# A change to a kernel

A Trainium2 kernel in raw Bass. Each change is traced through the code before it is run; then its result is given, and at the end why.

## The inputs

From the reference program:

~~~python
D_MODEL = 2048
BATCH = 1
SEQ = 256
DEPTH = 2
GRID_W = 64
D_MIX = D_MODEL
N_MIXERS = 4
D_GROUP = D_MIX // N_MIXERS
HEAD_DIM = 64
N_NA_HEADS = D_GROUP // HEAD_DIM
N_RET_HEADS = D_GROUP // HEAD_DIM
N_FFT_GROUPS = 4
FFT_GROUP_DIM = D_GROUP // N_FFT_GROUPS
NA_KH_MAX = 8
NA_KW = 16
RET_CHUNK = 128
CONV_WIDTH = 31
ROPE_BASE = 10000.0
EPS = 1e-6
N_IN_PIECES = 13
D_IN = N_IN_PIECES * D_GROUP
CTX_LEN = 256
N_MIXERS_2 = 2
N_POOL_LAYERS = (DEPTH + N_MIXERS_2 - 1) // N_MIXERS_2
N_MLA_LAYERS = DEPTH // N_MIXERS_2
POOL_WIDTH = D_MODEL
POOL_GROUPS = 4
POOL_GROUP_DIM = POOL_WIDTH // POOL_GROUPS
POOL_WINDOWS = (2, 4, 8, 16)
MLA_HEADS = 16
Q_LORA_RANK = 512
KV_LORA_RANK = 512
QK_NOPE_DIM = 128
QK_ROPE_DIM = 64
V_HEAD_DIM = 128
MLA_WIDTH = MLA_HEADS * V_HEAD_DIM
MLA_IN_WIDTH = Q_LORA_RANK + KV_LORA_RANK + QK_ROPE_DIM + MLA_WIDTH
MLA_SCALE = (QK_NOPE_DIM + QK_ROPE_DIM) ** -0.5
Q_BLOCK = 128
NORM_EPS = 1e-6
_drawn_inputs = setup_inputs
def setup_inputs(seed=0):
    out = dict(first_inputs(seed))
    for name, value in second_inputs(seed + 1).items():
        if name != "x":
            out[name + "_2"] = value
    return out
def setup_inputs(seed=0):
    import zlib
    import numpy as np
    out = dict(_drawn_inputs(seed))
    spreads = {}
    factors = {'norm_g': 8.0,
     'b_ada': 5.537,
     'na_rel_bias': 8.0,
     'conv_b': 8.0,
     'conv_ln_g': 8.0,
     'conv_ln_b': 8.0,
     'final_g': 29.602,
     'ada_b_2': 11.691,
     'pool_b_grp_2': 42.521,
     'mla_q_norm_2': 10.513,
     'post_norm_2': 3.232,
     'pool_scale_2': 4.172,
     'mla_kv_norm_2': 3.258}
    for name, (base, spread) in spreads.items():
        noise = np.random.default_rng([zlib.crc32(name.encode()), seed]).standard_normal(out[name].shape)
        drawn = base * np.exp(spread * noise) if base else spread * noise
        out[name] = __import__('jax').numpy.asarray(drawn.astype(out[name].dtype))
    for name, factor in factors.items():
        out[name] = (out[name] * factor).astype(out[name].dtype)
    return out
~~~

## The kernel

This version passes the check below. Parts that the changes do not touch are left out, as marked.

~~~python
import math
from contextlib import ExitStack
import numpy as np
import concourse.bass as bass
from concourse import mybir
F32 = mybir.dt.float32
F32R = mybir.dt.float32r
BF16 = mybir.dt.bfloat16
ALU = mybir.AluOpType
ACT = mybir.ActivationFunctionType
MUL, ADD, SUB, MAX = ALU.mult, ALU.add, ALU.subtract, ALU.max
SCHEDULE, OUT = {}, {}
UK, UQ, UV = [None, (2, 3), (1, 3), (1, 3)], [None, (2, 4), (2, 4), (2, 4)], [(2, 4), (2, 4), (2, 4), (2, 4)]
MO = [(1, 2), (1, 2), (1, 2, 2), None]
D = 2048
EPS = 1e-6
KB = 1024
F_X, F_G, NA_Q, NA_K, NA_V, NA_G, R_Q, R_K, R_V, R_G, CV_A, CV_B, CV_G = range(13)
# ... lines 19 to 26 left out
C_ONE, C_EPS, C_EDGE, C_ID, C_BLK, C_RR, C_RA, C_DFT, NCST = 0, 128, 132, 196, 324, 452, 580, 708, 964
T_ROT, T_EXP, T_POS, T_AX, NTAB = 0, 512, 1280, 2304, 2816
def plan():
    def t(key, l, col, n=4):
        return [(key, l, col + i * 128) for i in range(n)]
    def w(key, l, col, ks=range(4)):
        return [(key, l, k, col) for k in ks]
    u = []
    for l in range(2):
# ... lines 36 to 42 left out
            u += w("win", 1, NA_V * 512)
        u += t("win_t", l, F_G * 512) + [("fft", l, 0, 0)] + t("win_t", l, R_Q * 512) + t("win_t", l, R_K * 512)
        if l:
            u += w("win", 1, R_V * 512)
        u += t("win_t", l, NA_G * 512) + t("win_t", l, R_G * 512) + [("pw", l, 0, 0)] + t("win_t", l, CV_G * 512)
# ... lines 48 to 54 stand in the diff
    for g in range(4):
        if g == 0:
            u += [("uqn", 0, 0, 0), ("uqr", 0, 0, 0), ("uqr", 1, 0, 0), ("uk", 0, 0, 0)]
        else:
            u += [("uk", g, 0, 0), ("uqn", g, 0, 0)]
# ... lines 60 to 62 left out
class Queue:
    def __init__(self, sem):
        self.sem, self.ops, self.signals = sem, [], set()
# ... lines 66 to 77 left out
    def last(self):
        return (self, len(self.ops) - 1)
    def count(self):
        self.value = {i: n + 1 for n, i in enumerate(sorted(self.signals))}
    def emit(self, e):
        seen = {}
        for i, (fn, waits) in enumerate(self.ops):
# ... lines 85 to 94 left out
class Slot:
    def __init__(self, sem):
        self.sem, self.n = sem, 0
class Core:
    NRAW, NHI = 6, 3
    def __init__(self, nc, ctx, io):
        self.nc, self.ctx, self.io = nc, ctx, io
        sem = lambda n: ctx.enter_context(nc.semaphore(n))
        self.T, self.A, self.V, self.P, self.S = (Queue(sem("q_" + n)) for n in ("pe", "act", "dve", "pool", "sp"))
# ... lines 104 to 106 left out
        self.bank = {b: [] for b in range(8)}
# ... lines 108 to 118 left out
        end = self.o_ms + 2048
# ... lines 120 to 125 left out
        self.raw_r = [self.sb(o, [128, 2048], F32R) for o in places[:self.NRAW]]
        self.hi = [self.sb(self.o_hi + i * 8 * KB, [128, 2048], F32R) for i in range(self.NHI)]
        self.act_r = self.sb(self.o_a, [128, 2, 2, 16, 256], F32R)
        self.act_f = self.sb(self.o_a, [128, 2, 2, 16, 256])
        self.t_act = [[None] * 16, [None] * 16]
# ... lines 131 to 137 left out
        self.wc = self.sb(self.o_wc, [128, 384])
        self.wcn = 0
        self.row = self.sb(self.o_ms, [128, 512])
        self.ps = [ctx.enter_context(nc.psum_tensor(f"ps{i}", [128, 512], F32)) for i in range(8)]
        self.ident = self.cst[:, C_ID:C_ID + 128]
# ... lines 143 to 149 stand in the diff
        base, end = next(r for r in self.regions if r[0] <= off < r[1])
        if (base, dtype) not in self.views:
            width = (end - base) // (2 if dtype == BF16 else 4)
            self.views[base, dtype] = self.nc.alloc_sbuf_tensor_at(f"m{len(self.views)}", [128, width], dtype, offset=16512 + base)
        size, n = 2 if dtype == BF16 else 4, math.prod(shape[1:])
        a = (off - base) // size
        assert off + n * size <= end
# ... lines 157 to 177 left out
    def col(self, i, n=1):
        return self.wc[:, i:i + n]
    def vcol(self, name, i, n=1):
        return self.vec[:, VEC[name] + i:VEC[name] + i + n]
    def half(self, b, h):
        return self.ps[b][:, h * 256:h * 256 + 256]
    def dma(self, dst, src, slot, *w):
        if slot not in self.slots:
            self.slots[slot] = Slot(self.ctx.enter_context(self.nc.semaphore("d_" + slot)))
# ... lines 187 to 192 left out
    def act(self, dst, src, f, *w, **kw):
        want = self.TABLES.get(f, self.table)
        if want != self.table:
            self.table = want
            self.A.add(lambda e: e.preload_act_table_set(want), ())
        return self.A.add(lambda e: e.activation(dst, src, f, **kw), w)
    def copy(self, dst, src, *w, **kw):
        return self.act(dst, src, ACT.Copy, *w, **kw)
    def tt(self, dst, a, b, op, *w, q=None):
        return (q or self.V).add(lambda e: e.tensor_tensor(dst, a, b, op), w)
# ... lines 203 to 216 left out
    def mm(self, dst, l, r, start, stop, *w):
        return self.T.add(lambda e: e.matmul(dst, l, r, start=start, stop=stop), w)
# ... lines 219 to 233 left out
    def rstd(self, dst, src, scale, *w, eps=C_EPS):
        t = self.act(dst, src, ACT.Ln, *w, scale=scale, bias=self.cst[:, eps:eps + 1])
        return self.act(dst, dst, ACT.Exp, t, scale=-0.5), t
# ... lines 237 to 240 left out
    def h_low(self, h, kt, m, t):
        lo = self.stt(self.act_r[:, h, 1, kt, :], self.act_f[:, h, 1, kt, :], m.col("shift", kt), self.act_r[:, h, 0, kt, :].bitcast(F32),
                      ADD, SUB, t)
        self.t_act[h][kt] = lo
    def form_h(self, h, src, m, rs, *w):
        t1, t2 = {}, {}
        for n in range(18):
            if n < 16:
                x, t = src(n)
                t1[n] = self.h_scale(h, n, x, m, rs, t, *w)
                t2[n] = self.h_high(h, n, m, t1[n])
            if n >= 2:
                self.h_low(h, n - 2, m, t2[n - 2])
        return t1[15]
    def unit(self, key, pe, post=None, src=None, width=2048, ticks=None):
        if key is not None:
# ... lines 257 to 265 stand in the diff
            for kt in range(16):
                t = self.mm3(self.ps[b][:, off:off + n], Hk[:, kt, :], Lk[:, kt, :], rhs(0, kt), rhs(1, kt), kt == 0,
                             kt == 15, True, toks(kt), *([tok, self.bank[b] if free else None] if kt == 0 else []))
                if kt == 15:
                    done(t)
                if kt % 8 == 7:
                    yield t
        return pe
    def pe_tw(self, banks, n, rhs, toks, k0, first, last, done):
        def pe(H, L, tok):
            Hk, Lk = (x[:, :].rearrange("p (k n) -> p k n", k=4) for x in (H, L))
            for kt in range(4):
                for nb in range(4):
                    w = [toks(k0 + kt)]
                    if kt == 0:
                        w += [tok, self.bank[banks[nb]] if first else None]
# ... lines 282 to 290 left out
        def pe(H, L, tok):
            Hk, Lk = (x[:, :].rearrange("p (k n) -> p k n", k=4) for x in (H, L))
            for nb, (b, off) in enumerate(places):
                c = slice(nb * 128, nb * 128 + 128)
                for kt in range(4):
                    t = self.mm3(self.ps[b][:, off:off + n], Hk[:, kt, c], Lk[:, kt, c], rhs(0, kt), rhs(1, kt), kt == 0,
                                 kt == 3, True, toks(kt), tok, self.bank[b] if kt == 0 and off == 0 else None)
                done(nb, t)
                yield t
        return pe
    def pe_kf(self, banks, lhs, toks, k0, first, last, done):
        def pe(H, L, tok):
            Hk, Lk = (x[:, :].rearrange("p (k n) -> p k n", k=4) for x in (H, L))
            for kt in range(4):
                for blk, b in enumerate(banks):
                    t = self.mm3(self.ps[b][:, :], Hk[:, kt, :], Lk[:, kt, :], lhs(0, k0 + kt, blk), lhs(1, k0 + kt, blk),
                                 first and kt == 0, last and kt == 3, False, toks(k0 + kt), tok,
                                 self.bank[b] if first and kt == 0 else None)
                    if last and kt == 3:
                        done(blk, t)
                if kt % 2:
                    yield t
        return pe
    def pe_k4(self, banks, lhs, toks, done):
        def pe(H, L, tok):
            Hk, Lk = (x[:, :].rearrange("p (k n) -> p k n", k=4) for x in (H, L))
            for blk, b in enumerate(banks):
                for kt in range(4):
                    t = self.mm3(self.ps[b][:, :], Hk[:, kt, :], Lk[:, kt, :], lhs(0, kt, blk), lhs(1, kt, blk),
                                 kt == 0, kt == 3, False, toks(kt), tok, self.bank[b] if kt == 0 else None)
                done(blk, t)
                yield t
        return pe
    def ada_batch(self, whats, pairs, done=None, interleave=False):
        order = [(w, i) for i in range(16) for w in whats] if interleave else [(w, i) for w in whats for i in range(16)]
        jobs = []
# ... lines 327 to 349 left out
        a.tok = t
        if a.done:
            a.done()
    def run(self):
# ... lines 354 to 358 left out
        ring, holds = list(range(self.NRAW)), self.holds
# ... lines 360 to 390 left out
        state.update(high=0, low=0, ada=0)
        def ahead(m):
            last = min(m + 2, len(self.units) - 1)
# ... lines 394 to 398 left out
            before = None
            while before != tuple(state.values()):
                before = tuple(state.values())
                fetch()
                while state["high"] <= last and self.units[state["high"]].loaded:
# ... lines 404 to 410 left out
                    modulation()
        def lanes(m, phase):
            for lane in self.lanes:
                if lane[0] <= m and lane[2] in (None, phase):
# ... lines 415 to 450 stand in the diff
class Mod:
    def __init__(self, k, bias, l, norm, post=None):
        self.k, self.bias, self.norm = k, VEC[bias] + l * 48, VEC[norm] + l * 16
        self.post = None if post is None else VEC[post] + l * 16
        self.at = {"shift": k.cols(16), "gs": k.cols(16), "gate": k.cols(16)}
        self.t = {"shift": None, "gs": None, "gate": None}
    def col(self, what, i):
        return self.k.col(self.at[what] + i)
    def done(self, *what):
        assert None not in [self.t[x] for x in what]
        return [self.t[x] for x in what]
    def finish(self, what, a=0, b=16):
        k, v = self.k, self.k.vec
        o = k.wc[:, self.at[what] + a:self.at[what] + b]
        n = self.bias + {"shift": 0, "gs": 16, "gate": 32}[what]
        t = k.tt(o, o, v[:, n + a:n + b], ADD, k.V.last(), k.t_vec)
# ... lines 467 to 471 left out
def log_sigmoid(k):
    x = k.vcol("logits", 0, 32)
    k.lg = k.cols(32)
    tmp = k.sb(k.o_ms + KB, [128, 5, 32])
# ... lines 476 to 490 left out
class Layer:
    def __init__(self, k, l, mod):
        self.k, self.l, self.mod = k, l, mod
        self.tok, self.have, self.bank_busy = {}, {}, {6: False}
        self.x, self.acc, self.sq_read, self.n_sq = [None] * 16, {}, {}, 0
        k_ = k
        self.X4 = lambda nb: k_.sb(k_.Z(nb // 4), [128, 4, 256])[:, nb % 4, :]
        self.build()
# ... lines 499 to 512 left out
    def build(self):
        k, l = self.k, self.l
        self.begin = len(k.units)
# ... lines 516 to 542 left out
        last = self.piece("cv_g", CV_G, "O3", k.O(3), ACT.Silu)
        post = last.post
# ... lines 545 to 551 left out
        last.post = h_done
        self.out_wide()
        self.out_narrow()
        self.end = len(k.units) - 1
# ... lines 556 to 560 left out
    def next_banks(self, n):
        r = [(self.bank_n + i) % 4 for i in range(n)]
        self.bank_n = (self.bank_n + n) % 4
        return r
    def first_pieces(self):
        k, tok = self.k, self.tok
        bb = {NA_V: (0, 1), F_X: (2, 3), R_V: (4, 5)}
# ... lines 568 to 581 left out
        def post():
            self.evict_values("na_v", NA_V, bb[NA_V], "O3", k.O(3))
            self.evict_values("f_x", F_X, bb[F_X], "Z8", k.Z(8))
            w = k.take("Z0")
            for nb in range(2):
                t = k.copy(k.sb(k.Z(0), [128, 4, 256])[:, nb, :], k.half(6 + nb, 0), tok[CV_A, nb], w)
                k.bank[6 + nb] = [t]
            self.have["cv_a"] = [t]
            self.evict_values("r_v", R_V, bb[R_V], "O7", k.O(7))
# ... lines 591 to 601 left out
    def values(self, name, p, mem, off):
        k, bb = self.k, self.next_banks(2)
        for kq in range(4):
            u = k.unit(("win", self.l, kq, p * 512),
                       k.pe_kf(bb, self.h_lhs, self.h_tok, kq * 4, kq == 0, kq == 3, lambda blk, t: self.tok.__setitem__((p, blk), t)))
        u.post = lambda: self.evict_values(name, p, bb, mem, off)
    def wide_t(self, name, p, mem, off):
        k, bb = self.k, self.next_banks(4)
# ... lines 610 to 612 left out
        def post():
            w = k.take(mem)
            self.have[name] = []
            for nb, b in enumerate(bb):
                t = k.copy(k.sb(off, [128, 4, 256])[:, nb, :], k.half(b, 0), self.tok[p, nb], w)
                k.bank[b] = [t]
                self.have[name].append(t)
        u.post = post
    def piece(self, name, p, mem, off, f=ACT.Copy, nbs=range(4), **kw):
        k = self.k
        for nb in nbs:
# ... lines 624 to 628 left out
                def post(b=b, nb=nb):
                    w = k.take(mem) if nb == 1 else []
                    if nb == 1:
                        self.have[name] = []
                    t = k.act(k.sb(off, [128, 2, 512])[:, nb // 2, :], k.ps[b][:, :], f, self.tok[p, nb], w, **kw)
                    k.bank[b] = [t]
                    self.have[name].append(t)
# ... lines 636 to 641 left out
        halves = [[k.act_r[:, 1, s, 4 * m + 2 * i:4 * m + 2 * i + 2, :].rearrange("p a b -> p (a b)") for s in range(2)] for i in range(2)]
# ... lines 643 to 652 left out
        k, bb = self.k, self.next_banks(2)
        tok = {}
        def post():
            w = k.take(f"O{4 + m}")
            g = k.sb(gate_off, [128, 2, 512])
            t = self.o_out(m, [k.ps[b][:, :] for b in bb], [g[:, i, :] for i in range(2)], tok[1], tok[3], self.have[gate], w)
            for i in range(2):
                k.bank[bb[i]] = [t[i]]
            k.give([tok[3]], *mems)
        k.unit(key, k.pe_t4([(bb[0], 0), (bb[0], 256), (bb[1], 0), (bb[1], 256)], 256, lambda s, kt: src[s][:, kt, :], toks, tok.__setitem__), post)
    def pointwise(self):
        k, bb = self.k, self.next_banks(2)
        tok = {}
        def post():
            w = k.take("Z2")
            f = k.sb(k.Z(2), [128, 2, 512])
            self.have["pw"] = []
            for i in range(2):
                t = k.copy(f[:, i, :], k.ps[bb[i]][:, :], tok[2 * i + 1], w)
                k.bank[bb[i]] = [t]
                self.have["pw"].append(t)
            k.give([tok[3]], "Z0", "Z1")
        k.unit(("pw", self.l, 0, 0), k.pe_t4([(bb[0], 0), (bb[0], 256), (bb[1], 0), (bb[1], 256)], 256,
                                             lambda s, kt: self.s[s][:, kt, :], lambda kt: self.have["s"], tok.__setitem__), post)
    def conv(self):
        k, l = self.k, self.l
        a, g = k.sb(k.Z(0), [128, 4, 256]), k.sb(k.Z(3), [128, 4, 256])
        yield from self.wait_for("cv_b")
# ... lines 681 to 685 left out
        acc = a
# ... lines 687 to 704 left out
        sq = k.sb(k.Z(1), [128, 4, 256])
# ... lines 706 to 721 left out
        tr, tl = k.rstd(r[:, :], k.half(b, 1), 1.0 / 512, tm, w)
        k.bank[b] = [tl]
# ... lines 724 to 739 left out
    def fourier(self):
# ... lines 741 to 743 left out
        yield from self.wait_for("f_x")
# ... lines 745 to 772 left out
    def attention(self):
        k, l = self.k, self.l
        yield from self.wait_for("na_q", "na_k", "na_v")
# ... lines 776 to 791 left out
        done = []
# ... lines 793 to 851 left out
    def retention(self):
        k, l = self.k, self.l
        yield from self.wait_for("r_q", "r_k", "r_v")
        rq, rk, tmp, v = k.sb(k.Z(5), [128, 4, 256]), k.sb(k.Z(6), [128, 4, 256]), k.sb(k.Z(7), [128, 4, 256]), k.sb(k.O(7), [128, 2, 512])
# ... lines 856 to 858 left out
        o, sq, rr = k.sb(k.O(6), [128, 2, 512]), k.sb(k.O(2), [128, 2, 512]), k.sb(k.Z(7), [128, 2, 512])
# ... lines 860 to 889 left out
        t_raw, t_sq = [], []
# ... lines 891 to 937 left out
    def gates(self):
# ... lines 939 to 941 left out
        yield from self.wait_for("o_na", "na_g")
        yield 0
        k.give(self.o_out(M_NA, two(k.sb(k.O(1), [128, 2, 512])), two(g), self.have["o_na"], self.have["na_g"], k.take("O5")), "Z3")
        yield from self.wait_for("o_r", "r_g")
# ... lines 946 to 951 left out
        src = k.io["x"] if self.l == 0 else k.xs
        self.t_x = [k.dma(k.sb(k.Z(c), [128, 1024])[:, :], src[:, c * 1024:c * 1024 + 1024], f"x{c}", k.take(f"Z{c}"), k.t_spill) for c in range(4)]
# ... lines 954 to 958 left out
    def square(self, nb, w, scaled=False):
# ... lines 960 to 962 left out
        sq = k.sb(k.Z(4) + i * 2 * KB, [128, 512])
# ... lines 964 to 974 left out
        for nb in nbs:
            yield from self.squares_of(nb)
    def squares_of(self, nb):
        k, done = self.k, []
# ... lines 979 to 984 left out
        for n, (i, sq, t) in enumerate(done):
# ... lines 986 to 995 left out
        k, tok, n_sums = self.k, [], 1 + self.l
# ... lines 997 to 1006 left out
        k, tok = self.k, self.tok
        banks = self.next_banks(4)
        def post():
            for nb in range(4):
                self.residual(nb, k.half(banks[nb], 0), tok["out", nb])
                k.bank[banks[nb]] = [self.x[nb]]
            k.lanes.append([0, self.squares(0, 2), None])
# ... lines 1014 to 1016 left out
        u.post = post
    def out_narrow(self):
        k, tok = self.k, self.tok
        for nb in range(4, 16):
# ... lines 1021 to 1024 left out
                def post(b=b, nb=nb):
                    for n in (nb - 1, nb):
                        self.residual(n, k.half(b, n % 2), tok["out", nb])
                    k.bank[b] = [self.x[nb]]
                    if nb < 15:
                        k.lanes.append([0, self.squares(nb - 1), None])
# ... lines 1031 to 1037 left out
def start(k, mod):
    t = k.dma(k.crow[0][:, :], k.io["crows"][0:1, :].to_broadcast([128, D]), "row0")
    t_x = [k.dma(x_flat(k, c), dram_chunk(k.io["x"], c), f"x{c}", k.take(f"Z{c}")) for c in range(4)]
# ... lines 1041 to 1051 left out
    t_r, tl = k.rstd(k.row[:, 0:256], k.half(7, 0), 1.0 / D, t_q[3])
    k.bank[7] = [tl]
# ... lines 1054 to 1065 left out
        u.with_high = lambda: t2.append(k.h_high(0, j, mod, t1))
        u.with_low = lambda: k.h_low(0, j, mod, t2[0])
    jobs = k.ada_batch(["shift", "gs"], [(0, mod)], interleave=True)
# ... lines 1069 to 1071 left out
        k.jobs[j] = jobs[2 * j:2 * j + 2]
# ... lines 1073 to 1075 left out
        for _ in range(8):
# ... lines 1077 to 1079 left out
def layer_to_layer(k, a, b):
    t = a.sum_squares()
    k.give(t, "Z4", "Z5")
    t_r, tl = k.rstd(k.row[:, 0:256], k.half(6, 0), 1.0 / D, t, k.t_row)
    k.bank[6] = [tl]
    w = k.take("h")
    k.t_row = k.form_h(0, lambda kt: (a.X4(kt), a.x[kt]), b.mod, k.row[:, 0:256], t_r, b.mod.done("shift", "gs"), w)
# ... lines 1087 to 1092 left out
    k.t_act[1] = [None] * 16
def context_h(k, mod):
    while any(k.mem.get(n) is None for n in ("h", "Z6", "Z7", "Z8", "Z9")):
# ... lines 1096 to 1098 left out
    k.t_act[0] = [None] * 16
    for _ in range(4):
        yield
    tmp = [k.act_f[:, 0, 1, 8 + 4 * i:12 + 4 * i, :] for i in range(2)]
# ... lines 1103 to 1116 left out
    t_r, tl = k.rstd(r, k.half(7, 0), 1.0 / D, t, k.t_row)
    k.bank[7] = [tl]
    while None in (mod.t["gs"], mod.t["shift"]):
        yield
    def free(c, t):
        k.t_row = t
        k.give([t], f"Z{6 + c}")
    yield from spread_h(k, 0, lambda kt: x_chunk(k, 6 + kt // 4)[:, kt % 4, :], mod, r, free, t_r, mod.done("shift", "gs"), w, tl)
def spread_h(k, h, src, mod, r, free, *w):
    t1, t2 = {}, {}
    for c in range(5):
        yield 0
        for kt in range(4 * c, 4 * c + 4):
            if kt >= 4:
                k.h_low(h, kt - 4, mod, t2[kt - 4])
        if c < 4:
            for kt in range(4 * c, 4 * c + 4):
                t1[kt] = k.h_scale(h, kt, src(kt), mod, r, *w)
            free(c, t1[kt])
            yield 1
            for kt in range(4 * c, 4 * c + 4):
# ... lines 1138 to 1143 stand in the diff
    t2, _ = k.rstd(rb, rb, 1.0 / D, t1, eps=C_EPS + 1)
    t_r, tl = k.rstd(ra, k.half(6, 0), 1.0 / D, t, t1)
    k.bank[6], k.bank[7] = [tl], [t1]
    th = k.form_h(1, lambda kt: (a.X4(kt), a.x[kt]), mod, rb, t2, mod.done("shift", "gs"), a.tok["out", 15])
    k.t_spill = []
    for c in range(4):
        x = x_chunk(k, c)[:, :, :]
        k.t_row = k.tt(x, x, ra.unsqueeze(1).to_broadcast([128, 4, 256]), MUL, th)
        k.t_spill.append(k.dma(dram_chunk(k.xs, c), x_flat(k, c), f"xs{c}", k.t_row))
        k.give([k.t_spill[c]], f"Z{c}")
    k.give(t + [k.t_row], "Z4", "Z5")
class PoolLayer:
    def __init__(self, k, lat, ctx):
        self.k, self.lat, self.ctx = k, lat, ctx
        self.tok, self.t_u, self.t_p, self.t_grp, self.t_sg, self.t_y, self.t_win = {}, {}, {}, {}, {}, {}, {}
# ... lines 1159 to 1162 left out
        self.pl = k.sb(k.Z(2), [128, 4, 2, 256], F32R)
        self.plf = k.sb(k.Z(2), [128, 4, 2, 256])
        self.sg = k.sb(k.Z(4), [128, 4, 512])
        self.y2 = k.sb(k.Z(0), [128, 2, 16, 256])
        self.sq = [k.sb(k.Z(8) + i * 2 * KB, [128, 512]) for i in range(2)]
        self.acc = k.sb(k.Z(9), [128, 512])
# ... lines 1169 to 1173 left out
        assert None not in t
        return t
    def next_banks(self, n):
        r = [(self.bank_n + i) % 8 for i in range(n)]
        self.bank_n = (self.bank_n + n) % 8
        return r
    def note(self, *key):
        return lambda t: self.tok.__setitem__(key, t)
    def wide(self, key, post):
        k, bb = self.k, self.next_banks(4)
        for kq in range(4):
            u = k.unit((key, 0, kq, 0), k.pe_tw(bb, 512, self.rhs, self.act_tok, kq * 4, kq == 0, kq == 3,
                                                lambda nb, t: self.tok.__setitem__((key, nb), t)))
        def all_four():
            for nb in range(4):
                post(nb, bb[nb], self.tok[key, nb])
        u.post = all_four
    def narrow(self, key, col, blocks, post):
        k = self.k
        for nb in blocks:
# ... lines 1194 to 1208 stand in the diff
                                             lambda kt, g=g: self.t_p[g, kt], lambda nb, t, g=g: self.tok.__setitem__(("p", g, nb), t)),
                   lambda g=g, bb=bb: self.evict_p(g, bb), ticks=(1, 2, 3, 4) if g == 3 else None)
# ... lines 1211 to 1217 stand in the diff
        if g == 0 and nb == 0:
            self.w_up = k.take("Z6", "Z7", "Z8", "Z9")
            self.t_pad = [k.P.add(lambda e, a=a: e.memset(self.up[:, :, :, a:a + 8], 0.0), self.w_up) for a in (0, 264)]
        self.t_u[g, nb] = k.copy(self.up[:, nb, :, 8:264], k.ps[b][:, :].rearrange("p (s t) -> p s t", s=2), t, self.w_up,
                                 self.t_win.get((g - 1, nb)))
        k.bank[b] = [self.t_u[g, nb]]
    def evict_g(self, g, nb, b, t):
# ... lines 1225 to 1227 left out
        self.t_sg[g, nb] = k.act(self.sg[:, nb, :], k.ps[b][:, :], ACT.Silu, t, self.t_y.get(g - 1), self.w_sg)
        k.bank[b] = [self.t_sg[g, nb]]
        self.w_y = t
    def windows(self):
        k = self.k
        for g in range(4):
            width, left = 2 << g, 1 << g
# ... lines 1235 to 1258 left out
    def evict_p(self, g, bb):
# ... lines 1260 to 1262 left out
        for nb in range(4):
            sg = self.sg[:, nb, :]
            if g < 3:
                dst, y, gate = sg, k.ps[bb[nb]][:, :], sg
            else:
                dst, y, gate = k.act_f[:, :, 1, 12 + nb, :], k.ps[bb[nb]][:, :].rearrange("p (h t) -> p h t", h=2), sg.rearrange("p (h t) -> p h t", h=2)
# ... lines 1269 to 1278 left out
    def halves(self, kt, t):
        k = self.k
        f, hi, lo, s = k.act_f[:, :, 1, kt, :], k.act_r[:, :, 0, kt, :], k.act_r[:, :, 1, kt, :], k.vcol("pool_scale_2", kt)
        t = k.copy(hi, f, t, self.w_y, scale=s)
        k.t_act[0][kt] = k.t_act[1][kt] = k.stt(lo, f, s, hi.bitcast(F32), MUL, SUB, t)
    def reload(self):
        k = self.k
        k.t_act[0], k.t_act[1] = [None] * 16, [None] * 16
        t = {}
        for g in range(3):
            for h in range(2):
                t[g, h] = k.dma(k.act_f[:, h, 1, 4 * g:4 * g + 4, :], k.ys[g].rearrange("p (n h t) -> p h n t", n=4, h=2)[:, h, :, :],
                                f"yl{2 * g + h}", self.t_y[g], self.w_y)
        for g in range(3):
# ... lines 1293 to 1321 stand in the diff
                        t_used[i - 2] if i > 1 else st["row0"], k.t_spill[c] if h else None)
    def begin():
        st["row0"] = k.take("row0")
        fetch(0)
# ... lines 1326 to 1344 stand in the diff
        r = k.sb(k.Z(9) + 2 * KB + h * KB, [128, 256])
# ... lines 1346 to 1389 stand in the diff
        self.k, self.lat = k, lat
        self.tok, self.bank_n = {}, 0
        o, flat = k.o_a, lambda off: k.sb(off, [128, 4, 256])
        self.gT = k.sb(k.Z(4), [128, 16, 256])
        self.ol = k.sb(k.Z(4), [128, 16, 256], F32R)
        self.cq = [k.sb(k.Z(9), [128, 4, 256], F32R), k.sb(k.Z(8), [128, 4, 256], F32R), flat(k.Z(8))]
        self.ckv = [k.sb(k.Z(2), [128, 4, 512], F32R), k.sb(k.Z(0), [128, 4, 512], F32R), k.sb(k.Z(0), [128, 4, 512])]
        self.sq = {256: flat(k.o_row), 512: k.sb(k.o_row, [128, 4, 512])}
# ... lines 1398 to 1403 left out
        self.kr32, self.tmp = k.sb(k.o_row + 4 * KB, [128, 512]), k.sb(k.o_row + 6 * KB, [128, 2, 256])
        self.pr = [k.sb(o + 48 * KB + i * 4 * KB, [128, 2, 512]) for i in range(2)]
        self.pt = [flat(o + 56 * KB + i * 4 * KB) for i in range(2)]
        self.y2 = k.sb(k.Z(0), [128, 16, 256])
# ... lines 1408 to 1423 left out
    def banks(self, n):
# ... lines 1425 to 1427 left out
    def note(self, *key):
        return lambda t: self.tok.__setitem__(key, t)
    def note4(self, *key):
        return lambda nb, t: self.tok.__setitem__(key + (nb,), t)
    def build(self):
        k = self.k
        self.begin = len(k.units)
        def gate(first, dst, y, t):
# ... lines 1436 to 1438 left out
        bb = self.banks(4)
# ... lines 1440 to 1445 left out
        u.post = wide_gate
# ... lines 1447 to 1481 left out
        for nb in range(4):
# ... lines 1483 to 1485 left out
        k.unit(("kr", 0, 0), k.pe_tn(b_kr, 0, 512, self.all_rhs, self.all_tok, True, self.note("kr")), lambda: self.rotary_keys(b_kr))
        for g in range(4):
            self.group(g)
        k.lanes.append([self.begin, self.attention(), None])
        bo = self.banks(4)
        for kc in range(4):
            u = k.unit(("mout", 0, kc, 0), k.pe_tw(bo, 256, self.o_rhs, self.o_tok, kc * 4, kc == 0, kc == 3, self.note4("o")),
                       ticks=MO[kc])
        def wide_out():
            for nb in range(4):
                self.evict_o(nb, k.half(bo[nb], 0), bo[nb], nb)
        u.post = wide_out
        for nb in range(4, 16):
            if nb % 2 == 0:
                b = (4, 5, 0, 1, 2, 3)[nb // 2 - 2]
            u = k.unit(("mout_t", 0, nb * 128), k.pe_tn(b, nb % 2 * 256, 256, self.o_rhs, self.o_tok, nb % 2 == 0, self.note("o", nb)))
# ... lines 1502 to 1508 stand in the diff
        yield 1
        t = self.tok[name, "sq"] = k.mm(k.ps[b][:, 0:n], k.ones, self.sq[n][:, 0, :], True, True, t_sq, k.bank[b])
        yield 0
        t_r, tl = k.rstd(row, k.ps[b][:, 0:n], 1.0 / 512, t, k.t_row)
        k.bank[b] = [tl]
        ts = []
        for i in range(5):
            if i < 4:
                k.t_row = k.stt(c[2][:, i, :], c[2][:, i, :], k.vcol(norm, i), row, MUL, MUL, t_r, t_in)
                ts.append(k.copy(c[0][:, i, :], c[2][:, i, :], k.t_row, w))
            if i:
                self.tok[name, "ready", i - 1] = k.tt(c[1][:, i - 1, :], c[2][:, i - 1, :], c[0][:, i - 1, :].bitcast(F32), SUB, ts[i - 1])
    def rotary_keys(self, b):
        k = self.k
        self.w_h = [self.tok["kr",]]
        t1 = k.copy(self.kr32[:, :], k.ps[b][:, :], self.tok["kr",], self.tok["ckv", "sq"])
        k.bank[b] = [t1]
        k.t_tab = k.dma(k.tab[:, :], k.io["tab"][:, T_AX:T_AX + 512], "tab", k.t_tab_used)
        def turn():
            lat, tmp = self.kr32[:, 256:512], self.tmp[:, 0, :]
# ... lines 1529 to 1537 left out
    def group(self, g):
# ... lines 1539 to 1547 left out
        def keys(nb, t):
# ... lines 1549 to 1568 left out
        def values(blk, t):
            self.t_v[g, blk] = k.copy(self.v[g % 2][:, blk, :], k.ps[bv[blk]][:, :], t, self.w_h, self.t_o[4 * g - 5] if g > 1 else None)
            k.bank[bv[blk]] = [self.t_v[g, blk]]
            self.tok["v", g, blk] = t
        k.unit(("uv", g, 0, 0), k.pe_k4(bv, ckv_lhs, t_kv, values), ticks=UV[g])
    def rotary_queries(self, r, places, two, cq_rhs, t_q):
        k, br = self.k, self.banks(2)
        def rope():
# ... lines 1577 to 1580 left out
            def turn():
# ... lines 1582 to 1595 left out
                halves = (slice(0, 64), slice(64, 128))
# ... lines 1597 to 1605 left out
    def attention(self):
        k = self.k
        st = k.cols(16)
# ... lines 1609 to 1669 left out
    def evict_o(self, nb, y, b, last):
# ... lines 1671 to 1675 left out
        acc = k.sb(k.Z(9) + 2 * KB, [128, 256])
# ... lines 1677 to 1685 left out
        self.t_y2[nb] = k.copy(self.y2[:, nb, :], y, w, self.lat.done("gate"), scale=self.lat.col("gate", nb))
        k.bank[b] = [self.t_y2[nb]]
    def finish(self):
        k = self.k
        acc, sq = k.sb(k.Z(9) + 2 * KB, [128, 256]), k.sb(k.Z(9) + KB, [128, 256])
        k.mm(k.half(6, 0), k.ones, acc[:, :], True, False, self.t_acc, k.bank[6])
        t = k.mm(k.half(6, 0), k.ones, sq[:, :], False, True, self.t_sq15)
        t_r, _ = k.rstd(k.row[:, 0:256], k.half(6, 0), 1.0 / D, t, k.t_row)
        done = []
# ... lines 1695 to 1700 left out
def program(nc, io):
    ctx = ExitStack()
    with ctx:
# ... lines 1704 to 1706 left out
        pl, pc, ml, mc = (Mod(k, "ada_b_2", i, "pre_norm_2", "post_norm_2") for i in (0, 0, 1, 1))
        start(k, l0m)
        l0 = Layer(k, 0, l0m)
        l1 = Layer(k, 1, l1m)
        pool = PoolLayer(k, pl, pc)
        mla = MlaLayer(k, ml)
        def done(*mods):
            def f(what):
                w = k.V.last()
                for m in mods:
                    m.finish(what)
                return w
            return f
# ... lines 1720 to 1729 left out
        def mla_ss(what):
            w = done(ml, mc)(what)
            if what == "gs":
# ... lines 1733 to 1736 left out
        k.spread(k.ada_batch(["gate"], [(0, l0m)], done(l0m)), 16, 33, "g0")
        k.spread(k.ada_batch(["shift", "gs"], [(0, l1m)], done(l1m)), 34, l0.end - 2, "s1")
        k.spread(k.ada_batch(["gate"], [(0, l1m)], gate1), l1.begin + 3, l1.begin + 15, "g1")
        k.spread(k.ada_batch(["shift", "gs"], [(1, pl), (0, pc)], done(pl, pc)), l1.begin + 18, l1.begin + 62, "sp")
        k.spread(k.ada_batch(["gate"], [(1, pl), (0, pc)], done(pl, pc)), pool.begin + 3, pool.begin + 16, "gp")
        k.spread(k.ada_batch(["shift", "gs"], [(1, ml), (0, mc)], mla_ss), pool.begin + 17, pool.begin + 44, "sm")
        k.spread(k.ada_batch(["gate"], [(1, ml)], mla_gate), mla.begin + 3, mla.begin + 22, "gm")
# ... lines 1744 to 1751 stand in the diff
        queues = (k.T, k.A, k.V, k.P, k.S)
        for q in queues:
            q.count()
        b = ctx.enter_context(nc.Block())
        @b.tensor
        def _(e):
            k.T.emit(e)
        @b.scalar
        def _(e):
            k.A.emit(e)
        @b.vector
        def _(e):
            k.V.emit(e)
        @b.gpsimd
        def _(e):
            k.P.emit(e)
        @b.sync
        def _(e):
# ... lines 1770 to 1798 left out
    tok = np.arange(256)
# ... lines 1800 to 1817 left out
def arrays(x):
    x = {n: np.asarray(a) for n, a in x.items()}
    col = lambda a: a.reshape(-1, 128).T
# ... lines 1821 to 1833 left out
    first = np.clip(q - 8, 0, 48)
# ... lines 1835 to 1857 left out
    keys = plan()
    wm = np.empty((len(keys), 128, 2048), np.float32)
    for i, key in enumerate(keys):
        wm[i] = block(key)
    first = w_in[0].reshape(16, 128, 13, 512)
# ... lines 1863 to 1873 left out
def kernel(**inputs):
# ... lines 1875 to 1878 left out
    io = {n[3:]: nc.dram_tensor(n, a.shape, F32, kind="ExternalInput").ap() for n, a in host.items()}
    io["out"] = nc.dram_tensor("out_0_dram", (128, 4096), F32, kind="ExternalOutput").ap()
# ... lines 1881 to 1883 left out
~~~

## The check

Each version is built for the chip and then run in the instruction-level simulator with its race detector on. The run must end, and the outputs must be finite and agree with the reference within bounds. A version can fail by a data race, a semaphore race, a deadlock, NaN or inf, wrong values, a read of memory that it has not written, or a refusal by the build. The simulator fills memory that was never written with NaN and refuses most reads of bytes that still belong to an earlier tile.

## Change 1, to the kernel above

~~~diff
--- before.py
+++ after.py
@@ -48,7 +48,7 @@
         u += w("wout", l, 0, (M_NA, M_FFT, M_CV, M_RET))
         u += t("wout_t", l, 512, 12)
     for g in range(4):
-        u += t("pin_t", 0, g * 512) if g else w("pin", 0, 0)
+        u += t("pin_t", 0, g * 512)
         u += t("pin_t", 0, 2048 + g * 512) + [("grp", g, 0, 0)]
     u += w("pout", 0, 0) + t("pout_t", 0, 512, 12)
     u += w("min", 0, 1088) + t("min_t", 0, 1088 + 512, 12) + t("min_t", 0, 0, 8) + [("kr", 0, 0)]
@@ -143,7 +143,7 @@
         self.ones = self.cst[:, C_ONE:C_ONE + 128]
         self.xs = nc.dram_tensor("xs", [128, 4096], F32).ap()
         self.ys = nc.dram_tensor("ys", [3, 128, 2048], F32).ap()
-        self.units, self.jobs, self.lanes, self.later, self.holds = [], {}, [], [], {}
+        self.units, self.windows, self.jobs, self.lanes, self.later, self.holds = [], [], {}, [], [], {}
         self.t_row = self.t_spill = self.t_tab_used = None
         self.keys, self.nkey, self.nada = plan(), 0, 0
     def sb(self, off, shape, dtype=F32):
@@ -257,9 +257,20 @@
             assert self.keys[self.nkey] == key, (self.keys[self.nkey], key)
             src = self.io["wm"][self.nkey]
             self.nkey += 1
-        u = Unit(src, width, pe, post, ticks)
+        u = Unit(src, width, len(self.units))
         self.units.append(u)
-        return u
+        return self.window(u, pe, post, ticks) if pe else u
+    def window(self, u, pe, post=None, ticks=None, level=None, final=True):
+        u.window = Window(u, pe, post, ticks, u.m if level is None else level, final)
+        self.windows.append(u.window)
+        return u.window
+    def held(self, keys, parts, posts, ticks=((None,) * 3,) * 2):
+        us = [self.unit(key, None) for key in keys]
+        r = []
+        for i in range(2):
+            for j, u in enumerate(us):
+                r.append(self.window(u, parts[i](j), posts[i](j), ticks[i][j], us[j if i else 0].m, i == 1))
+        return r
     def pe_tn(self, b, off, n, rhs, toks, free, done):
         def pe(H, L, tok):
             Hk, Lk = (x[:, :].rearrange("p (k n) -> p k n", k=16) for x in (H, L))
@@ -415,36 +426,44 @@
                     lane[2] = next(lane[1], "end")
             self.lanes = [x for x in self.lanes if x[2] != "end"]
         ahead(-1)
-        for m, u in enumerate(self.units):
-            n = 0
-            if m and self.units[m - 1].post:
-                self.units[m - 1].post()
-            if m and self.units[m - 1].ticks is None:
-                lanes(m - 1, 0)
-            for t in u.pe(self.hi[m % self.NHI], self.raw_r[u.slot], u.t_lo):
+        before, now = None, 0
+        for w in self.windows:
+            n, u = 0, w.unit
+            if before:
+                if before.post:
+                    before.post()
+                if before.ticks is None:
+                    lanes(now, 0)
+            before, now = w, max(now, u.m)
+            for t in w.pe(self.hi[u.m % self.NHI], self.raw_r[u.slot], u.t_lo):
                 if n == 0:
                     for f in self.later:
                         f()
                     self.later.clear()
-                    ahead(m)
+                    ahead(w.level)
                 n += 1
-                for _ in range((u.ticks or ()).count(n)):
-                    lanes(m, 1)
-                    lanes(m, 0)
-            u.tok = t
-            ahead(m)
-            if u.ticks is None:
-                lanes(m, 1)
-            if u.boundary:
-                if u.post:
-                    u.post()
-                    u.post = None
-                u.boundary()
+                for _ in range((w.ticks or ()).count(n)):
+                    lanes(now, 1)
+                    lanes(now, 0)
+            if w.final:
+                u.tok = t
+            ahead(w.level)
+            if w.ticks is None:
+                lanes(now, 1)
+            if w.boundary:
+                if w.post:
+                    w.post()
+                    w.post = None
+                w.boundary()
         assert all(next(lane[1], "end") == "end" for lane in self.lanes)
 class Unit:
-    def __init__(self, src, width, pe, post, ticks):
-        self.src, self.width, self.pe, self.post, self.ticks = src, width, pe, post, ticks
-        self.boundary = self.with_high = self.with_low = None
+    def __init__(self, src, width, m):
+        self.src, self.width, self.m = src, width, m
+        self.with_high = self.with_low = None
+class Window:
+    def __init__(self, unit, pe, post, ticks, level, final):
+        self.unit, self.pe, self.post, self.ticks, self.level, self.final = unit, pe, post, ticks, level, final
+        self.boundary = None
 class Ada:
     def __init__(self, src, what, i, pairs, done):
         self.src, self.width, self.what, self.i, self.pairs, self.done = src, 2048, what, i, pairs, done
@@ -1138,6 +1157,7 @@
                 t2[kt] = k.h_high(h, kt, mod, t1[kt])
 def layer_to_pool(k, a, mod):
     t = a.sum_squares()
+    yield 0
     ra, rb = k.row[:, 0:256], k.row[:, 256:512]
     t1 = k.smul(rb, k.half(6, 0), EPS, t, k.t_row)
     t1 = k.tt(rb, rb, k.half(7, 0), ADD, t1)
@@ -1194,15 +1214,29 @@
             b, = self.next_banks(1)
             k.unit((key, 0, col + nb * 128), k.pe_tn(b, 0, 512, self.rhs, self.act_tok, True, self.note(key, col, nb)),
                    lambda nb=nb, b=b: post(nb, b, self.tok[key, col, nb]))
+    def held3(self, key, col, blocks, halves, posts, ticks, banks=None):
+        k, n = self.k, len(blocks)
+        bb = banks or self.next_banks(n) * 2
+        def products(i):
+            h = halves[i]
+            rhs, tok = lambda s, kt: k.act_r[:, h, s, kt, :], lambda kt: self.half_tok(h, kt)
+            return lambda j: k.pe_tn(bb[i * n + j], h * 256, 256, rhs, tok, True, self.note(key, col, blocks[j], h))
+        def after(i):
+            if posts[i] is None:
+                return lambda j: None
+            return lambda j: lambda: posts[i](blocks[j], bb[i * n + j], self.tok[key, col, blocks[j], halves[i]])
+        return k.held([(key, 0, col + nb * 128) for nb in blocks], [products(0), products(1)], [after(0), after(1)], ticks)
+    def half_tok(self, h, kt):
+        assert self.k.t_act[h][kt] is not None
+        return self.k.t_act[h][kt]
     def build(self):
         k = self.k
         self.begin = len(k.units)
         for g in range(4):
             u_post = lambda nb, b, t, g=g: self.evict_u(g, nb, b, t)
             if g == 0:
-                self.wide("pin", u_post)
-            else:
-                self.narrow("pin_t", g * 512, range(4), u_post)
+                self.first = self.held3("pin_t", 0, range(3), (0, 1), [None, u_post], (((1,), None, None), (None,) * 3))
+            self.narrow("pin_t", g * 512, range(0 if g else 3, 4), u_post)
             self.narrow("pin_t", 2048 + g * 512, range(4), lambda nb, b, t, g=g: self.evict_g(g, nb, b, t))
             bb = self.next_banks(4)
             k.unit(("grp", g, 0, 0), k.pe_t4([(b, 0) for b in bb], 512, lambda s, kt: (self.ph, self.pl)[s][:, kt, :, :],
@@ -1211,7 +1245,9 @@
         k.lanes.append([self.begin + 4, self.windows(), None])
         k.lanes.append([len(k.units) - 1, self.reload(), None])
         self.wide("pout", self.evict_o)
-        self.narrow("pout_t", 0, range(4, 16), self.evict_o)
+        self.narrow("pout_t", 0, range(4, 13), self.evict_o)
+        self.last = self.held3("pout_t", 0, range(13, 16), (1, 0), [lambda nb, b, t: self.evict_o(nb, b, t, (1,)), lambda nb, b, t: self.evict_o(nb, b, t, (0,))],
+                               (((), (), ()), ((), (1, 2), (1, 2))), (0, 1, 2, 3, 4, 5))
         self.end = len(k.units) - 1
     def evict_u(self, g, nb, b, t):
         k = self.k
@@ -1293,29 +1329,36 @@
             for nb in range(4):
                 self.halves(4 * g + nb, [t[g, 0], t[g, 1]])
             yield
-    def evict_o(self, nb, b, tok):
+    def evict_o(self, nb, b, tok, halves=(0, 1)):
         k = self.k
         if nb == 0:
             self.w_y2 = k.take(*[f"Z{i}" for i in range(10)])
-            self.t_sq, self.t_y2 = {}, {}
+            self.t_sq, self.t_y2, self.t_acc, self.t_last = {}, {}, {}, {}
         q = self.acc if nb == 0 else self.sq[nb % 2]
-        t = k.act(q[:, :], k.ps[b][:, :], ACT.Square, tok, self.w_y2, self.t_sq.get(nb % 2))
-        if nb == 0:
-            self.t_acc = t
-        elif nb < 15:
-            self.t_acc = self.t_sq[nb % 2] = k.tt(self.acc[:, :], self.acc[:, :], q[:, :], ADD, t, self.t_acc, q=k.P)
-        else:
-            self.t_sq15 = t
-        for h, m in enumerate((self.ctx, self.lat)):
-            self.t_y2[h, nb] = k.copy(self.y2[:, h, nb, :], k.half(b, h), tok, self.w_y2, m.done("gate"), scale=m.col("gate", nb))
-        k.bank[b] = [self.t_y2[1, nb]]
+        c = slice(halves[0] * 256, halves[-1] * 256 + 256)
+        t = k.act(q[:, c], k.ps[b][:, c], ACT.Square, tok, self.w_y2, [self.t_sq.get((nb % 2, h)) for h in halves])
+        if 0 < nb < 15:
+            t = k.tt(self.acc[:, c], self.acc[:, c], q[:, c], ADD, t, [self.t_acc[h] for h in halves], q=k.P)
+        for h in halves:
+            if nb < 15:
+                self.t_acc[h] = self.t_sq[nb % 2, h] = t
+            else:
+                self.t_last[h] = t
+            m = (self.ctx, self.lat)[h]
+            tb = self.t_y2[h, nb] = k.copy(self.y2[:, h, nb, :], k.half(b, h), tok, self.w_y2, m.done("gate"), scale=m.col("gate", nb))
+        k.bank[b] = [tb]
+    def sum_o(self, h, b):
+        k, c = self.k, slice(h * 256, h * 256 + 256)
+        k.mm(k.half(b, 0), k.ones, self.acc[:, c], True, False, self.t_acc[h], k.bank[b])
+        return k.mm(k.half(b, 0), k.ones, self.sq[1][:, c], False, True, self.t_last[h])
 def pool_to_mla(k, p, lat, ctx):
     x_in = [k.sb(k.o_row + i * 4 * KB, [128, 4, 256]) for i in range(2)]
     x_in_flat = [k.sb(k.o_row + i * 4 * KB, [128, 1024]) for i in range(2)]
-    tmp = [k.act_f[:, 0, 1, 8 + 4 * i:12 + 4 * i, :] for i in range(2)]
+    tmp = [[k.act_f[:, h, 1, 8 + 4 * i:12 + 4 * i, :] for i in range(2)] for h in range(2)]
     src = [(1, c) for c in range(4)] + [(0, c) for c in range(4)]
     t_in, t_used, t_tmp, t_x, t_sq, st = {}, {}, {}, {}, {}, {}
     y = lambda h, c: p.y2[:, h, 4 * c:4 * c + 4, :]
+    w_last = lambda h: p.tok["pout_t", 0, 15, h]
     def fetch(i):
         h, c = src[i]
         t_in[i] = k.dma(x_in_flat[i % 2][:, :], dram_chunk(k.xs if h else k.io["ctx"], c), f"xi{i % 2}",
@@ -1326,19 +1369,23 @@
         fetch(1)
         yield
     k.lanes.append([p.end - 4, begin(), None])
+    def row(h, t, b):
+        st["row", h], tl = k.rstd(k.row[:, h * 256:h * 256 + 256], k.half(b, 0), 1.0 / D, t, k.t_row)
+        k.bank[b] = [tl]
     def chunk_x(i):
         h, c = src[i]
         r = k.row[:, h * 256:h * 256 + 256].unsqueeze(1).to_broadcast([128, 4, 256])
-        k.t_row = t = k.tt(y(h, c), y(h, c), r, MUL, st["row"], p.t_y2[h, 4 * c + 3])
+        k.t_row = t = k.tt(y(h, c), y(h, c), r, MUL, st["row", h], p.t_y2[h, 4 * c + 3])
         t_x[h, c] = t_used[i] = k.tt(y(h, c), y(h, c), x_in[i % 2][:, :, :], ADD, t, t_in[i])
         if i + 2 < 8:
             fetch(i + 2)
     def chunk_square(i):
-        t_sq[i] = k.act(tmp[i % 2], y(*src[i]), ACT.Square, t_x[src[i]], t_tmp.get(i - 2), st["free"])
+        h = src[i][0]
+        t_sq[i] = k.act(tmp[h][i % 2], y(*src[i]), ACT.Square, t_x[src[i]], t_tmp.get(i - 2), w_last(h))
     def chunk_sum(i, b):
-        c = src[i][1]
+        h, c = src[i]
         for j in range(4):
-            t = k.mm(k.half(b, 0), k.ones, tmp[i % 2][:, j, :], c == 0 and j == 0, c == 3 and j == 3, t_sq[i], k.bank[b] if c == 0 and j == 0 else None)
+            t = k.mm(k.half(b, 0), k.ones, tmp[h][i % 2][:, j, :], c == 0 and j == 0, c == 3 and j == 3, t_sq[i], k.bank[b] if c == 0 and j == 0 else None)
         t_tmp[i] = t
         return t
     def norm(h, t, b):
@@ -1346,44 +1393,49 @@
         t_r, tl = k.rstd(r[:, :], k.half(b, 0), 1.0 / D, t)
         k.bank[b] = [tl]
         return r[:, :], t_r, tl
+    def latents():
+        def begin():
+            row(1, p.sum_o(1, 6), 6)
+            for i in range(4):
+                chunk_x(i)
+                chunk_square(i)
+        k.later.append(begin)
+        k.lanes.append([0, sums(), 1])
+    def sums():
+        for i in range(4):
+            st["sum"] = chunk_sum(i, 7)
+            yield 1
     def boundary():
-        b, = p.next_banks(1)
-        k.mm(k.ps[b][:, :], k.ones, p.acc[:, :], True, False, p.t_acc, k.bank[b])
-        t = k.mm(k.ps[b][:, :], k.ones, p.sq[1][:, :], False, True, p.t_sq15)
-        st["row"], tl = k.rstd(k.row[:, :], k.ps[b][:, :], 1.0 / D, t, k.t_row)
-        k.bank[b] = [tl]
-        st["free"] = [p.tok["pout_t", 0, 15]]
+        r, t_r, tl = norm(1, st["sum"], 7)
         k.t_act[0], k.t_act[1] = [None] * 16, [None] * 16
-        for i in range(4):
-            chunk_x(i)
-            chunk_square(i)
-            t = chunk_sum(i, 6)
-        r, t_r, tl = norm(1, t, 6)
-        t = k.form_h(1, lambda kt: (p.y2[:, 1, kt, :], t_x[1, kt // 4]), lat, r, t_r, lat.done("shift", "gs"), st["free"])
+        t = k.form_h(1, lambda kt: (p.y2[:, 1, kt, :], t_x[1, kt // 4]), lat, r, t_r, lat.done("shift", "gs"), w_last(1))
         k.t_spill = [k.dma(dram_chunk(k.xs, c), x_flat(k, 4 + c), f"xs{c}", t_x[1, c]) for c in range(4)]
         for c in range(4):
             k.give([k.t_spill[c], t], f"Z{4 + c}")
-        k.lanes.append([p.end + 1, context(), None])
+        k.lanes.append([0, context(), None])
     def context():
-        for i in range(4, 8):
-            yield 0
-            chunk_x(i)
+        yield 1
+        t = p.sum_o(0, 6)
+        yield 0
+        row(0, t, 6)
+        for i in range(4, 9):
+            if i < 8:
+                chunk_x(i)
+            if i > 4:
+                chunk_square(i - 1)
             yield 1
-            chunk_square(i)
             if i > 4:
                 t = chunk_sum(i - 1, 7)
-        yield 0
-        yield 1
-        t = chunk_sum(7, 7)
-        yield 0
+            yield 0
         r, t_r, tl = norm(0, t, 7)
         def free(c, t):
             k.give([t], f"Z{c}")
             if c == 3:
                 k.give([t_used[7]], "row0")
                 k.give([t], "Z8", "Z9")
-        yield from spread_h(k, 0, lambda kt: p.y2[:, 0, kt, :], ctx, r, free, t_r, *t_x.values(), ctx.done("shift", "gs"), st["free"], tl)
-    k.units[p.end].boundary = boundary
+        yield from spread_h(k, 0, lambda kt: p.y2[:, 0, kt, :], ctx, r, free, t_r, *t_x.values(), ctx.done("shift", "gs"), w_last(0), tl)
+    p.last[2].boundary = latents
+    p.last[5].boundary = boundary
 class MlaLayer:
     SCALE = (128 + 64) ** -0.5
     def __init__(self, k, lat):
@@ -1502,7 +1554,7 @@
             if nb % 2:
                 u.post = lambda nb=nb, b=b: [self.evict_o(n, k.half(b, n % 2), b, nb) for n in (nb - 1, nb)]
         self.end = len(k.units) - 1
-        k.units[self.end].boundary = self.finish
+        k.units[self.end].window.boundary = self.finish
     def latent(self, n, c, norm, t_sq, t_in, name, w):
         k = self.k
         b, row = 7, k.row[:, 0:n]
@@ -1744,8 +1796,8 @@
         def end0():
             layer_to_layer(k, l0, l1)
             change_row(1, 1, k.t_row1)
-        k.units[l0.end].boundary = end0
-        k.units[l1.end].boundary = lambda: layer_to_pool(k, l1, pl)
+        k.units[l0.end].window.boundary = end0
+        k.units[l1.end].window.boundary = lambda: k.lanes.append([0, layer_to_pool(k, l1, pl), 1])
         k.lanes.append([l1.begin + 54, context_h(k, pc), None])
         pool_to_mla(k, pool, ml, mc)
         k.run()
~~~

### Trace

1. Hunks in order.
 - `plan`: the `pin` wide keys for g=0 become four `pin_t` keys.
 - `Core`: adds a `windows` list.
 - `unit`/`window`/`held`: a unit is a weight load, a window is one pass of products; `held` gives three units two passes each.
 - `run`: loops over windows; `u.tok` is set only by a final window; `ahead` takes `w.level`.
 - `Unit`/`Window`: the fields are split between them.
 - `layer_to_pool`: becomes a generator with a `yield 0` after `sum_squares`.
 - `held3`, `half_tok`, `build`: pool blocks 0 to 2 of `pin_t` and 13 to 15 of `pout_t` run half by half; the last set uses banks 0 to 5.
 - `evict_o`/`sum_o`: tokens per half, columns `c`.
 - `pool_to_mla`: `tmp` per half, `row`, `latents`, `sums`, a new `boundary` and a new `context`.
 - `MlaLayer`, `program`: boundaries move to windows, and `layer_to_pool` becomes a lane of phase 1.

2. Key order. `t("pin_t", 0, 0)` gives columns 0, 128, 256, 384. `held3(..., range(3))` takes 0, 128, 256 and `narrow(..., range(3, 4))` takes 384. The assert in `unit` holds, and the unit count stays 4, so `self.begin + 4` for the `windows()` lane means the same unit.

3. Can a held weight be overwritten between its two passes? Let the units be m0, m0+1, m0+2. First-pass windows carry level m0, so `last = m0 + 2` and nothing past m0+2 is formed. With `NHI` = 3 the slots are exactly those of the three units. In the second pass, j=0 has level m0. Window j=1 has level m0+1 and allows m0+3, which takes the slot of m0, whose `tok` was set by its final window. The release of raw slots is in left-out lines; the levels printed are consistent with it.

4. First held set, PSUM. `self.next_banks(n) * 2` gives the same three banks twice, with offset `h * 256`. The second pass starts a new group in a bank where half 0 is finished. By the Trainium skill's PSUM page `first_mm` clears bits and not data, so the first half survives. The evict waits on the half-1 token, and matmuls complete in program order, so both halves are there.

5. Is half 1 formed before its pass? `layer_to_pool` is appended with phase 1. Window 0 has ticks `(1,)`: after its eighth kt, `lanes(now, 1)` runs `sum_squares`, then `lanes(now, 0)` runs `form_h(1, ...)`. Windows 0 to 2 read half 0 only. `half_tok` asserts the tokens, and the matmuls wait on them. `sum_squares` is left out, but its results are read from banks 6 and 7, away from the three banks of the held set (the start value of the pool's `bank_n` is left out).

6. Does `start`, which sets `u.with_high`, now set it on a Window? The line that binds `u` is left out, so nothing is concluded.

7. `evict_o` per half. Block 13 of half 1 writes `sq[1][:, 256:512]` and waits on `t_sq[1, 1]`, the Pool add of block 11. Block 15 of half 1 waits on the add of block 13. Half 0 later writes columns 0:256, disjoint from what `sum_o(1, 6)` reads. `acc` adds wait on `t_acc[h]`, so each Pool add is ordered by a wait. These accesses are covered.

8. Last set's timing. Windows 0 to 2 (half 1, banks 0 to 2) have ticks `()`. `p.last[2].boundary = latents` runs after window 2: it puts `begin` on `k.later` and appends `[0, sums(), 1]`. Window 3 (half 0, block 13, ticks `()`) reaches its first yield and runs `k.later`, hence `begin`. It runs no lanes. Windows 4 and 5 have ticks `(1, 2)`, so `sums` advances at four points: sums 0 and 1 in window 4, sums 2 and 3 in window 5.

9. `begin` by hand. `row(1, p.sum_o(1, 6), 6)` first. Then for i = 0..3: `chunk_x(i)`, `chunk_square(i)`. The square writes `tmp[h][i % 2]` with waits `t_x[src[i]], t_tmp.get(i - 2), w_last(h)`.
 - i=0: writes `tmp[1][0]`, kt 8 to 11 of half 1, low part. `t_tmp.get(-2)` is None.
 - i=1: writes `tmp[1][1]`, kt 12 to 15.
 - i=2: writes `tmp[1][0]` again; the wait is `t_tmp.get(0)`.
 - i=3: writes `tmp[1][1]` again; the wait is `t_tmp.get(1)`.

10. Is `t_tmp[0]` set by then? The only assignment is `t_tmp[i] = t` in `chunk_sum`. `chunk_sum(0, 7)` is called from `sums`, first advanced in window 4 by step 8, after `begin` has run completely in window 3. So `t_tmp.get(0)` and `t_tmp.get(1)` are both None, and squares 2 and 3 carry no wait on the readers of squares 0 and 1. The removed loop called `chunk_x`, `chunk_square`, `chunk_sum` for each i, which had set `t_tmp[0]` before square 2.

11. Does something else order the pair? The reader is `chunk_sum(0, 7)` on TensorE: four matmuls over `tmp[1][0][:, j, :]`, waiting on `t_sq[0]` and, for j=0, `k.bank[7]`. `t_sq[0]` is ScalarE's token of square 0, which says nothing about square 2.
 - TensorE in window 4 also waits on bank 4, freed by an earlier eviction, and on weights m0+1, formed before `begin` (level m0 allows nothing new in window 3).
 - Bank 7's token is older than `begin`.
 - In the other direction, square 2 waits on `t_x[1, 2]`, which needs `t_in[2]`, `t_used`, the row and `t_y2[1, 11]`; none of these follows `chunk_sum(0)`.
 - `w_last(1)` is the end of window 2, before it.
 So the ScalarE write of square 2 and the TensorE read of sum 0 on the same SBUF bytes have no order. The same holds for square 3 and sum 1.

12. What the values would be: TensorE reaches sum 0 only after window 3 and half of window 4, so chunk 2's squares can stand in place of chunk 0's when sum 0 reads. Chunks 2 and 3 would then count twice in the latent norm. That is finite and wrong, but it is the consequence of the unordered pair.

13. Remaining places. `context` emits square i-1 at trip i and sum i-1 after `yield 1` of the same trip; square 6 comes at i=7, after sum 4 at i=5, so `t_tmp.get(4)` is set and that rotation is ordered. `fetch(2)` and `fetch(3)` use the old `k.t_spill`, and the new spill waits on `t_x[1, c]`, itself behind `t_in`, so DRAM is ordered. `tmp[0]` waits on `w_last(0)`, the last half-0 product.

14. Weighing. Held weights, banks and per-half accumulators hold on the printed lines. The two-slot `tmp[1]` is filled four times before any sum is issued, with the reuse wait evaluating to None. The missing edge is there on every schedule; wrong values depend on timing and come behind it. The forecast is a data race between ScalarE's square 2 and TensorE's sum 0, with wrong values as second choice.

Verdict before the run: it fails with a data race (chance of passing: 4 in 100).

### Result

The version failed with a data race.

~~~text
RaceCondition: Single-core race (core 0)
WRITE(m6_55) without proper synchronization with prior op READ(m6_55) which is PE instruction #9193, but this WRITE is only synchronized with PE instructions through #9144.
Prior Instruction I-9648 :  PE Matmult wait:S[q_act]>=666 out=[dt.float32@ps7_set:[[512, 128], [1, 256]]] in=[dt.float32@m6_55_set+14336:[[16384, 128], [1, 256]], dt.float32@m22_71_set:[[968, 128], [1, 128]]] start_tensor_calc=True stop_tensor_calc=False tile_size=(128, 128) tile_position=(0, 0) 
Current Instruction I-14432 : ACT Activation wait:S[q_dve]>=1159 out=[dt.float32@m6_55_set+14336:[[16384, 128], [1, 1024]]] in=[dt.float32@m7_56_set+6144:[[10240, 128], [1, 1024]], 0, 1, 0] func=ActivationFunctionType.Square  update:S[q_act]++1
~~~

## Trying a fix

Steps 10 and 11 found this. Offset 14336 in `m6_55` is half 1, low part, kt 8: `tmp[1][0]`. PE #9193 is sum 0's first product; I-14432 reads y2 at 6144, chunk 2, so it is square 2. Four chunks need four places, since sums run later.

~~~diff
--- before.py
+++ after.py
@@ -1355,7 +1355,7 @@
     x_in = [k.sb(k.o_row + i * 4 * KB, [128, 4, 256]) for i in range(2)]
     x_in_flat = [k.sb(k.o_row + i * 4 * KB, [128, 1024]) for i in range(2)]
-    tmp = [[k.act_f[:, h, 1, 8 + 4 * i:12 + 4 * i, :] for i in range(2)] for h in range(2)]
+    tmp = [[k.act_f[:, h, 1, 4 * c:4 * c + 4, :] for c in range(4)] for h in range(2)]
     src = [(1, c) for c in range(4)] + [(0, c) for c in range(4)]
-    t_in, t_used, t_tmp, t_x, t_sq, st = {}, {}, {}, {}, {}, {}
+    t_in, t_used, t_x, t_sq, st = {}, {}, {}, {}, {}
     y = lambda h, c: p.y2[:, h, 4 * c:4 * c + 4, :]
     w_last = lambda h: p.tok["pout_t", 0, 15, h]
@@ -1381,11 +1381,10 @@
             fetch(i + 2)
     def chunk_square(i):
-        h = src[i][0]
-        t_sq[i] = k.act(tmp[h][i % 2], y(*src[i]), ACT.Square, t_x[src[i]], t_tmp.get(i - 2), w_last(h))
+        h, c = src[i]
+        t_sq[i] = k.act(tmp[h][c], y(h, c), ACT.Square, t_x[h, c], w_last(h))
     def chunk_sum(i, b):
         h, c = src[i]
         for j in range(4):
-            t = k.mm(k.half(b, 0), k.ones, tmp[h][i % 2][:, j, :], c == 0 and j == 0, c == 3 and j == 3, t_sq[i], k.bank[b] if c == 0 and j == 0 else None)
-        t_tmp[i] = t
+            t = k.mm(k.half(b, 0), k.ones, tmp[h][c][:, j, :], c == 0 and j == 0, c == 3 and j == 3, t_sq[i], k.bank[b] if c == 0 and j == 0 else None)
         return t
     def norm(h, t, b):
~~~

Each chunk's squares get their own 4 KiB of that half's low part, 16 KiB in all, already allocated. `w_last(h)` puts the writes behind that half's last product, and the new h waits for `t_r`, which follows the last sum, so no place is reused early. The order of emission stays. The main risk is a second fault hidden behind the first, most likely in `context`, whose sums use bank 7 as `latent` does. Chance of passing: 84 in 100.

The patched version passed the check.

The patched version passed, so the check found no second fault behind the first; it was not run on a chip. The patch cures the fault: no place in `tmp` is reused within a half, and `latents` keeps its early squares. It gives up nothing of the change and takes twice the scratch in each half's low part. Half 0 was ordered already (step 13), and its new places were not tested alone. Issuing each sum before its place's next square would also do.

## Why change 1 failed

A wait exists only if its token is recorded when the operation is issued; `.get` on a missing key gives None, which is no wait. Before the change each latent square was issued together with its sum in one loop, so the token for the square two chunks later was already there.

A chip would be exposed too: the Trainium skill's overview page says that engines synchronise only through semaphores and that unsynchronised access to the same memory is a real hazard. In the failing run the read came first; wrong sums were not seen.

The trace in hindsight. The forecast was right. Step 10 decided it by finding that `t_tmp` is assigned only in `chunk_sum`, first called after `begin` has issued all four squares. Step 11 then named square 2 against sum 0, the pair that the message reports, and its claim that `w_last(1)` lies before the read agrees with a write synchronised only through #9144. Step 12's overwritten sums stay conditional, since the read preceded the write in that run. Step 5's "away from the three banks" rests on a left-out `bank_n`, and steps 3 and 6 on left-out lines. The patched version passed, so the rest of the change holds in the check.

To carry over. When a change splits a write-then-read loop so that all writes are issued before the reads, check whether a reuse wait looked up by `.get` is already recorded at that moment; a missing token is silently no wait, and the pair is then safe only if something else orders it.
